# A change to a kernel

A Trainium2 kernel in raw Bass. Each change is traced through the code before it is run; then its result is given, and at the end why.

## The inputs

From the reference program:

~~~python
D_MODEL = 1024
BATCH = 1
SEQ = 512
DEPTH = 1
GRID_W = 64
CTX_LEN = 256
N_ADA = 6
DIFF_HEADS = 8
DIFF_DH = 64
Q_W = 2 * DIFF_HEADS * DIFF_DH
K_W = 2 * DIFF_HEADS * DIFF_DH
V_W = DIFF_HEADS * 2 * DIFF_DH
ATTN_OUT = V_W
Q_BLK = 128
ROPE_BASE = 10000.0
SGU_CHUNK = 128
SGU_GROUPS = 8
SGU_W = 1024
SGU_GROUP_W = SGU_W // SGU_GROUPS
Z_W = 2 * SGU_W
GATE_W = 2 * D_MODEL
IN_W = Q_W + K_W + V_W + Z_W + GATE_W
PEER_HEADS = 8
PEER_N_KEYS = 128
PEER_N_EXPERTS = PEER_N_KEYS * PEER_N_KEYS
PEER_TOPK = 16
PEER_PK_DIM = 128
PEER_Q_DIM = 2 * PEER_PK_DIM
PEER_BLK = 128
RMS_EPS = 1e-6
DEPTH_2 = 2
N_MIXERS = 2
RWKV_HEAD = 64
RWKV_HEADS = D_MODEL // RWKV_HEAD
DECAY_LORA = 64
AAA_LORA = 64
MV_LORA = 32
GATE_LORA = 160
GN_EPS = 64e-5
N_RWKV_BRANCHES = 6
ATT_HEADS = 16
QK_HEAD = 64
V_HEAD = 64
Q_LORA = 256
KV_LORA = 128
IDX_HEADS = 8
IDX_DIM = 64
TOPK_MAX = 256
Q_BLOCK = 128
DSA_IN = Q_LORA + KV_LORA + IDX_DIM + IDX_HEADS
REL_BUCKETS = 32
REL_MAX_DIST = 128
def setup_inputs(seed=0):
    out = dict(first_inputs(seed))
    for name, value in second_inputs(seed + 1).items():
        if name != "x":
            out[name + "_2"] = value
    return out
def setup_inputs(seed=0):
    import zlib
    import numpy as np
    out = dict(_drawn_inputs(seed))
    spreads = {}
    factors = {'g_pre_mix': 4.968,
     'g_post_mix': 6.045,
     'g_post_ffn': 8.0,
     'b_gate': 8.0,
     'lambda_q1': 4.087,
     'lambda_q2': 8.0,
     'lambda_k2': 3.921,
     'subln_g': 7.364,
     'sgu_ln_g': 7.849,
     'sgu_ln_b': 7.892,
     'sgu_b': 7.763,
     'rwkv_w1_2': 5.348,
     'rwkv_w2_2': 5.242,
     'rwkv_a0_2': 5.475,
     'rwkv_k_k_2': 8.0,
     'rwkv_k_a_2': 5.014,
     'rwkv_lnx_g_2': 8.0,
     'rwkv_lnx_b_2': 8.0,
     'dsa_q_norm_g_2': 8.0,
     'dsa_kv_norm_g_2': 8.0,
     'dsa_kidx_g_2': 8.0,
     'dsa_kidx_b_2': 8.0,
     'ffn_conv_b_2': 5.959}
    for name, (base, spread) in spreads.items():
        noise = np.random.default_rng([zlib.crc32(name.encode()), seed]).standard_normal(out[name].shape)
        drawn = base * np.exp(spread * noise) if base else spread * noise
        out[name] = __import__('jax').numpy.asarray(drawn.astype(out[name].dtype))
    for name, factor in factors.items():
        out[name] = (out[name] * factor).astype(out[name].dtype)
    return out
~~~

## The kernel

This version passes the check below. Parts that the changes do not touch are left out, as marked.

~~~python
from contextlib import ExitStack, contextmanager
import numpy as np
import concourse.bass as bass
from concourse import mybir
F32 = mybir.dt.float32
F32R = mybir.dt.float32r
U32 = mybir.dt.uint32
ALU = mybir.AluOpType
ACT = mybir.ActivationFunctionType
AX = mybir.AxisListType
P = 128
D = 1024
T = 512
CTX = 256
KD = D // P
TT = T // P
W = 512
HEADS = 16
DH = 64
LK = T + CTX
# ... lines 21 to 30 left out
def phase(nc, *names, also=()):
    with ExitStack() as ctx:
        sems = [ctx.enter_context(nc.semaphore(n, num=SEM_BASE + i)) for i, n in enumerate(names)]
        yield sems
        first = min([SEM_BASE, *(sem.num for sem in also)])
        nc.all_engine_barrier(sems_to_clear=range(first, SEM_BASE + len(names)))
def gather_semaphores(nc, ctx, table, slots):
    first = GATHER_BASE[table]
    return [ctx.enter_context(nc.semaphore(f"{table}{n}_rows_loaded", num=first + n)) for n in range(slots)]
class Steps:
    def __init__(self, eng, sem):
        self.eng, self.sem, self.n = eng, sem, 0
    def __call__(self, ins, wait=True):
        ins.then_inc(self.sem, 1)
# ... lines 45 to 49 left out
def tensors(nc, ctx):
    def sb(name, shape, dt=F32):
        return ctx.enter_context(nc.sbuf_tensor(name, shape, dt, allow_name_mangling=True))
    def ps(name, shape, dt=F32):
        return ctx.enter_context(nc.psum_tensor(name, shape, dt, allow_name_mangling=True))
    return sb, ps
def root_reciprocal(pool, steps, out, src, eps, mhalf):
    steps(pool.tensor_scalar(out, src, eps, None, ALU.add))
    return pool.tensor_tensor(out, out, mhalf, ALU.pow)
def over_partitions(row):
    return row.to_broadcast([P, row.shape[1]])
def product3(pe, out, left, right, start, stop):
    pe.matmul(out, left[0], right[0], start=start, stop=False)
    pe.matmul(out, left[0], right[1], start=False, stop=False)
    return pe.matmul(out, left[1], right[0], start=False, stop=stop)
def split_pair(nc, ctx, name, tokens=T):
    sb, _ = tensors(nc, ctx)
    return tuple(sb(f"{name}_{part}", [P, KD, tokens], F32R) for part in ("hi", "lo"))
def split_lo(dve, split, i, acc, hi_done, copied):
    cols = slice(i * P, (i + 1) * P)
    dve.wait_ge(hi_done, i + 1)
    dve.tensor_tensor(split[1][:, :, cols], acc[:, i % 2], split[0][:, :, cols].bitcast(F32), ALU.subtract).then_inc(copied, 1)
def diff_attention(nc, d, split, kept, kept_loaded):
    VH = 8
# ... lines 74 to 87 stand in the diff
        hold = sb("at_hold", [P, (TT + KT) * D + P])
        v = sb("at_v", [P, KT, D])
        qT = sb("at_qT", [P, KD, T])
        kT = sb("at_kT", [P, KD, LK])
        lam4 = sb("at_lam4", [P, 4, DH])
        lam = sb("at_lam", [P, 8])
        gs = sb("at_gs", [P, P])
        tmp = sb("at_tmp", [P, 2, DH])
        e = sb("at_e", [P, 2, 2, LK])
        a = sb("at_a", [P, 2, LK])
# ... lines 98 to 146 stand in the diff
                            rows = slice(DH * c, DH * c + DH)
                            lhs = qT[rows, h, i * P:(i + 1) * P]
                            pe.matmul(sc[:, c, 0:W], lhs, kT[rows, h, 0:W], start=True, stop=True)
                            pe.matmul(sc[:, c, W:LK], lhs, kT[rows, h, W:LK], start=True,
                                      stop=True).then_inc(scores_done, 1)
                    if 2 <= n <= N + 1:
                        m = n - 2
                        pe.wait_ge(probs_done, m + 1)
# ... lines 155 to 197 stand in the diff
                        for c in range(2):
# ... lines 199 to 229 stand in the diff
                step.wait()
                dve.sem_inc(lam_summed, 1)
# ... lines 232 to 238 stand in the diff
                    step(dve.scalar_tensor_tensor(rs[:, 1, m:m + 1], rs[:, 1, m:m + 1], lam[:, 5:6], st[:, m, 2:3],
                                                  ALU.mult, ALU.mult))
                    if m >= 2:
                        dve.wait_ge(probs_turned, m - 1)
# ... lines 243 to 278 stand in the diff
    U, V, GA, GS, Y = 3 * D, 4 * D, 5 * D, 6 * D, 0
    first_col = [V, V + W, U, U + W, D, D + W, 2 * D, 2 * D + W, 0, W, GA, GA + W, GS, GS + W, Y, Y + W]
    KV, Q = (4, 5, 6, 7), (8, 9)
    tiles = [6 if b in KV else 4 for b in range(NB)]
    before = [sum(tiles[:b]) for b in range(NB + 1)]
    bank_at = [before[b] + (2 + G if b > 4 else 0) + (2 * TT if b > Q[-1] else 0) for b in range(NB)]
    SUM = bank_at[4] + tiles[4]
    MIX, TURN = SUM + 2, bank_at[Q[-1]] + tiles[Q[-1]]
    copied_before = [sum(tiles[4:b]) for b in range(NB + 1)]
    stores = [b for b in range(NB) if b in KV + Q + (10, 11, 14, 15)]
    stored_before = {b: sum(tiles[c] for c in stores if c < b) for b in stores}
    with phase(nc, "r0_loaded", "r1_loaded", "r2_loaded", "r3_loaded", "r4_loaded", "r5_loaded", "r6_loaded", "r7_loaded",
               "s0_stored", "s1_stored", "s2_stored", "s3_stored", "s4_stored", "s5_stored", "s6_stored", "s7_stored",
               "small_loaded", "w_hi", "w_lo", "slice_used", "unit_done", "gelu_done", "averaged", "rooted", "v_done", "mixed",
               "gated", "turned", "hi_done", "lo_done", "copied", "ga_done", "gs_done", "rotated", "c_loaded", "silu_done",
               "x0_loaded", "x1_loaded", "x2_loaded", "x3_loaded", "x4_loaded", "x5_loaded",
               "a0_loaded", "a1_loaded", "a2_loaded", "a3_loaded", "a0_begun", "a1_begun", "a2_begun", "a3_begun", "squared", "row_rooted", "row_scaled", "row_turned", "row_out",
               "mod_summed", "mod_out", "mod_turned", "mod_added", "h_hi", "h_full", "h_lo",
               "m0_loaded", "m1_loaded", "m2_loaded", "m3_loaded", "added_up", "late_summed", "late_row", "late_stored",
               "pool_steps", "dve_steps") as (
            r0_loaded, r1_loaded, r2_loaded, r3_loaded, r4_loaded, r5_loaded, r6_loaded, r7_loaded,
            s0_stored, s1_stored, s2_stored, s3_stored, s4_stored, s5_stored, s6_stored, s7_stored,
            small_loaded, w_hi, w_lo, slice_used, unit_done, gelu_done, averaged, rooted, v_done, mixed,
            gated, turned, hi_done, lo_done, copied, ga_done, gs_done, rotated, c_loaded, silu_done,
            x0_loaded, x1_loaded, x2_loaded, x3_loaded, x4_loaded, x5_loaded,
            a0_loaded, a1_loaded, a2_loaded, a3_loaded, a0_begun, a1_begun, a2_begun, a3_begun, squared, row_rooted, row_scaled, row_turned, row_out,
            mod_summed, mod_out, mod_turned, mod_added, h_hi, h_full, h_lo,
            m0_loaded, m1_loaded, m2_loaded, m3_loaded, added_up, late_summed, late_row, late_stored,
            pool_steps, dve_steps), ExitStack() as ctx:
        sb, ps = tensors(nc, ctx)
        with ExitStack() as own:
            early, _ = tensors(nc, own)
            ada = [early("ip_ada", [P, 2, KD, W])]
        with ExitStack() as own:
# ... lines 313 to 316 left out
        with ExitStack() as own:
            early, _ = tensors(nc, own)
            rows = early("ip_rows", [P, XT, D])
            xT = early("ip_xT", [P, KD, LK])
        h = split_pair(nc, ctx, "ip_h", LK)
        with ExitStack() as own:
# ... lines 323 to 334 left out
        st = sb("ip_st", [P, TT, 2, 6])
        mv = sb("ip_mv", [P, TT, 2])
        rs = sb("ip_rs", [P, TT])
        mhalf = sb("ip_mhalf", [P, 1])
        ident = sb("ip_ident", [P, P])
        rope = sb("ip_rope", [P, 2, TT, DH])
# ... lines 341 to 348 left out
        ss = sb("ip_ss", [P, XT])
# ... lines 350 to 353 left out
        acc = ps("ip_acc", [P, 8, W])
        junk = stage[:, 0:2].rearrange("p a w -> p (a w)")
        gs = z[:, :, D:2 * D]
# ... lines 357 to 383 left out
        def used(eng, n):
            b, k = divmod(n, KD)
# ... lines 386 to 389 left out
        def cols(b):
            return slice(first_col[b] % D, first_col[b] % D + W)
        def row_turn(i):
            return acc[:, i % 2 * 2:i % 2 * 2 + 2, :].rearrange("p b w -> p (b w)").rearrange("p (k t) -> p k t", k=KD)
        def side(u):
            return slice(CTX, LK) if u == 0 else slice(0, CTX)
        turned_tiles = [(b, t) for b in (4, 5) for t in range(2, 6)] + [(b, t) for b in Q for t in range(TT)]
        with nc.Block() as block:
            @block.sync
            def _(sp):
                def load(n):
                    b, k = divmod(n, KD)
# ... lines 402 to 405 left out
                def store(b):
                    for t in range(tiles[b]):
                        n = stored_before[b] + t
                        rows = slice(t * P, (t + 1) * P)
# ... lines 410 to 420 left out
                def load_piece(j):
                    k, q = divmod(j, 4)
# ... lines 423 to 429 left out
                sp.dma_start(ident[:], d["ident"]).then_inc(c_loaded, 16)
                sp.dma_start(bcol[:], d["b_cols"]).then_inc(c_loaded, 16)
                sp.dma_start(gcol[:], d["g_cols"]).then_inc(c_loaded, 16)
                for n in range(AB):
                    for u in range(2):
                        half = slice(u * KD // 2, (u + 1) * KD // 2)
# ... lines 436 to 439 left out
                for b in range(NB + 2):
                    for k in range(KD):
# ... lines 442 to 448 left out
                        if n == NB * KD - 1:
# ... lines 450 to 452 left out
                            sp.dma_start(kept[2][:], d["ident"]).then_inc(kept_loaded[0], 16)
# ... lines 454 to 466 left out
            def _(pe):
                def product(b):
                    xh, xl = s if b >= 14 else h
                    start = 0 if b in KV or b >= 14 else CTX
                    for k in range(KD):
# ... lines 472 to 477 left out
                        for t in range(tiles[b]):
                            if k == 0:
                                free(pe, bank_at[b] + t)
                            tok = slice(start + t * P, start + (t + 1) * P)
# ... lines 482 to 503 left out
                def turn_rows(n):
                    pe.wait_ge(row_scaled, n + 1)
                    if n >= 2:
                        pe.wait_ge(row_out, n - 1)
                    for k in range(KD):
                        mm = pe.transpose(row_turn(n)[:, k, :], rows[:, row_order[n], k * P:(k + 1) * P], ident[:])
                    mm.then_inc(row_turned, 1)
# ... lines 511 to 519 left out
                for b in range(NB):
# ... lines 521 to 531 left out
                    if b == 4:
                        pe.wait_ge(small_loaded, 112)
# ... lines 534 to 538 left out
                    if b == Q[-1]:
                        pe.wait_ge(gated, G)
                        for i in range(TT):
# ... lines 542 to 545 left out
                            mm.then_inc(turned, 1)
            @block.scalar
            def _(act):
# ... lines 549 to 553 left out
                def scale_rows(n):
                    i = row_order[n]
                    act.wait_ge(row_rooted, n + 1)
                    act.activation(rows[:, i], rows[:, i], ACT.Copy, scale=rstd[:, i:i + 1]).then_inc(row_scaled, 1)
                def split_h(u, k):
                    act.activation(h[0][:, k, side(u)], xT[:, k, side(u)], ACT.Identity, bias=vec[:, k, u:u + 1],
                                   scale=gain[:, k, u:u + 1]).then_inc(h_hi, 1)
                act.wait_ge(c_loaded, 64)
                act.activation(cs[:], cc[:], ACT.Silu).then_inc(silu_done, 1)
                for n, i in enumerate(row_order):
                    act.wait_ge(x_loaded[i], 16)
                    if n:
                        act.wait_ge(squared, n)
                    act.activation(junk, rows[:, i], ACT.Square, scale=D ** -0.5, accum_out=ss[:, i:i + 1]).then_inc(squared, 1)
# ... lines 568 to 578 left out
                act.dma_start(ws[:], d["sgu_wT"]).then_inc(small_loaded, 16)
                act.dma_start(bs[:], d["sgu_bT"]).then_inc(small_loaded, 16)
                act.dma_start(gv[:], over_partitions(d["sgu_ln_g"])).then_inc(small_loaded, 16)
                act.dma_start(bv[:], over_partitions(d["sgu_ln_b"])).then_inc(small_loaded, 16)
                act.dma_start(bg[:], over_partitions(d["b_gate"])).then_inc(small_loaded, 16)
                act.dma_start(rope[:], d["rope"]).then_inc(small_loaded, 16)
                act.dma_start(late[:], d["b_late"]).then_inc(small_loaded, 16)
# ... lines 586 to 588 left out
                for b in range(NB):
# ... lines 590 to 597 left out
                    if b == Q[-1]:
                        act.wait_ge(late_stored, 16)
                        for i in range(TT):
                            act.wait_ge(turned, i + 1)
# ... lines 602 to 607 left out
                    if b in (12, 13):
                        for t in range(TT):
                            act.wait_ge(copied, copied_before[b] + t + 1)
                            act.activation(gs[:, t, cols(b)], gs[:, t, cols(b)], ACT.Sigmoid).then_inc(gs_done, 1)
            @block.gpsimd
            def _(pool):
                steps = Steps(pool, pool_steps)
                steps(pool.memset(mhalf[:], -0.5))
                steps(pool.memset(xhalf[:], -0.5))
                for n, i in enumerate(row_order):
                    pool.wait_ge(squared, n + 1)
                    root_reciprocal(pool, steps, rstd[:, i:i + 1], ss[:, i:i + 1], 1e-6, xhalf[:, i:i + 1]).then_inc(row_rooted, 1)
                for n in range(NB * KD):
                    pool.wait_ge(w_hi, n + 1)
                    pool.tensor_tensor(wl[:, n % RING], raw[:, n % RING], wh[:, n % RING].bitcast(F32),
                                       ALU.subtract).then_inc(w_lo, 1)
                    if n == 5 * KD - 1:
                        for i in range(TT):
                            pool.wait_ge(averaged, i + 1)
                            root_reciprocal(pool, steps, rs[:, i:i + 1], mv[:, i, 1:2], 1e-5, mhalf[:]).then_inc(rooted, 1)
            @block.vector
            def _(dve):
# ... lines 630 to 669 left out
                def lower_h(u, k):
# ... lines 671 to 674 left out
                    dve.tensor_tensor(h[1][:, k, side(u)], at, h[0][:, k, side(u)].bitcast(F32), ALU.subtract).then_inc(h_lo, 1)
# ... lines 676 to 701 left out
                dve.wait_ge(small_loaded, 112)
                for i in range(TT):
                    v = z[:, i, D:2 * D]
                    dve.wait_ge(gelu_done, TT + i + 1)
                    for half in range(2):
                        step(dve.bn_stats(st[:, i, half, :], v[:, half * W:(half + 1) * W]), wait=False)
                    step.wait()
                    dve.bn_aggr(mv[:, i, :], st[:, i].rearrange("p s c -> p (s c)")).then_inc(averaged, 1)
                for i in range(TT):
# ... lines 711 to 714 left out
                    dve.scalar_tensor_tensor(v, v, rs[:, i:i + 1], bv[:], ALU.mult, ALU.add).then_inc(v_done, 1)
# ... lines 716 to 728 left out
                for i in range(TT):
                    at = slice(i * P, (i + 1) * P)
                    dve.wait_ge(hi_done, i + 1)
                    dve.tensor_tensor(s[1][:, :, at], turn(i), s[0][:, :, at].bitcast(F32), ALU.subtract).then_inc(lo_done, 1)
# ... lines 733 to 738 left out
                for b in (14, 15):
                    for t in range(TT):
                        dve.wait_ge(unit_done, before[b] + t + 1)
                        dve.wait_ge(gs_done, (b - 14) * TT + t + 1)
                        dve.tensor_tensor(place(b, t), bank(bank_at[b] + t), gs[:, t, cols(b)], ALU.mult).then_inc(copied, 1)
def mix_and_query(nc, d, x, keys_in, keys_loaded):
    CR, QB = 16, 4
    with phase(nc, "a0_loaded", "a1_loaded", "a2_loaded", "a3_loaded", "o0_loaded", "o1_loaded", "c0_loaded", "c1_loaded", "c2_loaded",
# ... lines 747 to 755 left out
        sb, ps = tensors(nc, ctx)
        xh, xl = x
        xr = sb("mq_x", [P, D])
        rows = sb("mq_rows", [P, 2, D])
# ... lines 760 to 763 left out
        st = sb("mq_st", [P, TT, 4])
        mhalf = sb("mq_mhalf", [P, 1])
        ident = sb("mq_ident", [P, P])
# ... lines 767 to 808 left out
        with nc.Block() as block:
            @block.sync
            def _(sp):
# ... lines 812 to 881 left out
                for n in range(7, QB * TT):
                    store_q(n)
                    if n == 10:
                        sp.wait_ge(o_done, TT)
# ... lines 886 to 894 left out
            def _(pe):
# ... lines 896 to 910 left out
                def turn_rows(n, j):
                    pe.wait_ge(rows_ready, j + 1)
                    for k in range(KD):
                        mm = pe.transpose(turn(n)[:, k, :], rows[:, j % 2, k * P:(k + 1) * P], ident[:])
                    mm.then_inc(turned, 1)
# ... lines 916 to 978 left out
            def _(act):
# ... lines 980 to 982 left out
                def o_split(k):
                    act.wait_ge(o_loaded[k % 2], 16 * (k // 2 + 1))
                    act.activation(oh[:, k], raw[:, k % 2], ACT.Copy).then_inc(o_hi, 1)
# ... lines 986 to 996 left out
                def copy_hi(n, i, j):
                    act.wait_ge(turned, j + 1)
                    act.activation(xh[:, :, tok(i)], turn(n), ACT.Copy).then_inc(hi_done, 1)
                def square_y(i):
                    act.wait_ge(o_done, i + 1)
                    if i:
                        act.wait_ge(summed, 2 * i)
                    act.activation(halves(junk[:]), pair(O[i]), ACT.Square, scale=D ** -0.5,
                                   accum_out=st[:, i, 0:1]).then_inc(summed, 1)
                def square_x(i):
                    act.wait_ge(x_done, i + 1)
                    act.wait_ge(summed, 2 * i + 1)
                    act.activation(junk[:], xs[i][:], ACT.Square, scale=D ** -0.5, accum_out=st[:, i, 2:3]).then_inc(summed, 1)
# ... lines 1010 to 1064 left out
            def _(pool):
                steps = Steps(pool, pool_steps)
# ... lines 1067 to 1073 left out
                def root(i, at):
# ... lines 1075 to 1100 left out
            def _(dve):
                step = Steps(dve, dve_steps)
                def combine(i):
                    c = rows[:, i % 2]
                    dve.wait_ge(a_done, i + 1)
                    dve.wait_ge(gates_loaded, 32 * (i + 1))
                    if i >= 2:
                        dve.wait_ge(turned, i - 1)
                    step(dve.tensor_tensor(halves(c), pair(A[i]), halves(gates[:, 0]), ALU.mult))
                    dve.tensor_tensor(c, c, gates[:, 1], ALU.add).then_inc(rows_ready, 1)
                    dve.wait_ge(rows_ready, i + 1)
                    dve.sem_inc(combined, 1)
# ... lines 1113 to 1152 left out
PH = 8
TK = 16
NK = 128
HK = PH * TK
SEG = 2 * PH
# ... lines 1158 to 1171 left out
    sb, _ = tensors(nc, ctx)
# ... lines 1173 to 1179 left out
def expert_scores(nc, d, x, ut, ut_loaded, total, picked, weight, n_loaded, keyed, first):
# ... lines 1181 to 1192 left out
    with phase(nc, "u0_loaded", "u1_loaded", "u2_loaded", "u3_loaded", "u_hi", "u_lo", "h_done", "gelu_done",
# ... lines 1194 to 1205 left out
        sb, ps = tensors(nc, ctx)
        xh, xl = x
        hb = ps("ex_hb", [P, 2, T])
        with ExitStack() as own:
            sb, ps = tensors(nc, own)
            q = sb("ec_q", [P, 2, SEG, NK])
            junk = sb("ec_junk", [P, 2, NK])
            ss = sb("ec_ss", [P, TT, SEG])
            mhalf = sb("ec_mhalf", [P, SEG])
            keys = sb("ec_keys", [P, 2, NK])
            qT = sb("ec_qT", [P, SEG, P])
# ... lines 1217 to 1226 left out
            part = sb("ec_part", [P, 4, PH, TK], U32)
# ... lines 1228 to 1231 left out
            sc = ps("ec_sc", [P, SEG, NK])
        with ExitStack() as own:
            sb, ps = tensors(nc, own)
# ... lines 1235 to 1238 left out
        sb, ps = tensors(nc, ctx)
# ... lines 1240 to 1245 left out
        ident = sb("ec_ident", [P, P])
# ... lines 1247 to 1257 left out
        with nc.Block() as block:
# ... lines 1259 to 1264 left out
                def step(at, n):
                    sp.wait_ge(u_lo, at + 1)
                    load_u(at + SLOTS, n % SLOTS)
                    store(at - LATE, n - LATE)
# ... lines 1269 to 1364 left out
            def _(act):
# ... lines 1366 to 1375 left out
                def square(i):
                    act.wait_ge(loaded[i], 16)
                    for g in range(SEG):
                        if i * SEG + g >= 2:
                            act.wait_ge(squared, i * SEG + g - 1)
                        act.activation(junk[:, g % 2, :], q[:, i % 2, g, :], ACT.Square, scale=NK ** -0.5,
                                       accum_out=ss[:, i, g:g + 1]).then_inc(squared, 1)
# ... lines 1383 to 1476 left out
            def _(pool):
                steps = Steps(pool, pool_steps)
# ... lines 1479 to 1484 left out
                def root(i):
# ... lines 1486 to 1511 left out
            def _(dve):
# ... lines 1513 to 1558 left out
                def heads(rows):
# ... lines 1560 to 1647 left out
def expert_sums(nc, d, total, picked, weight, n_loaded, keyed, ready, next_in, next_loaded, rows_stored):
# ... lines 1649 to 1652 left out
    with phase(nc, "e0_loaded", "e1_loaded", "v0_loaded", "v1_loaded", "v_hi", "v_lo", "gated", "act_hi", "act_lo", "key_done",
# ... lines 1654 to 1658 left out
        sb, ps = tensors(nc, ctx)
# ... lines 1660 to 1669 left out
        ident = sb("jn_ident", [P, P])
        junk = sb("jn_junk", [P, 2, D])
        st = sb("jn_st", [P, TT, 2])
        mhalf = sb("jn_mhalf", [P, 1])
# ... lines 1674 to 1686 left out
        with nc.Block() as block:
# ... lines 1688 to 1754 left out
            def _(act):
# ... lines 1756 to 1768 left out
                def square(i):
                    if i:
                        act.wait_ge(out_done, i)
                    else:
                        act.wait_ge(summed, NK + 1)
                    if i >= 2:
                        act.wait_ge(squared, i - 1)
                    act.activation(junk[:, i % 2], y_row(i), ACT.Square, scale=D ** -0.5, accum_out=st[:, i, 0:1]).then_inc(squared, 1)
# ... lines 1777 to 1789 left out
            def _(pool):
                steps = Steps(pool, pool_steps)
# ... lines 1792 to 1842 left out
        sb, _ = tensors(nc, own)
# ... lines 1844 to 1854 left out
def projected_ffn(nc, d, x, w, n, x_in, x_out, first, onward=None, onward_loaded=None, bias_stored=None):
# ... lines 1856 to 1865 left out
    with phase(nc, "p0_loaded", "p1_loaded", "p2_loaded", "p3_loaded", "p_hi", "p_lo", "rows_loaded", "vec_loaded", "tile_done",
# ... lines 1867 to 1876 left out
        sb, ps = tensors(nc, ctx)
# ... lines 1878 to 1881 left out
        ident = sb("pf_ident", [P, P])
        st = sb("pf_st", [P, 2, TT, 2, 6])
        mv = sb("pf_mv", [P, 2, TT, 2])
        rs = sb("pf_rs", [P, 2, TT])
        mhalf = sb("pf_mhalf", [P, 2])
# ... lines 1887 to 1917 left out
        order = [b for half in (1, 0) for b in range(half * 4, half * 4 + 4)]
# ... lines 1919 to 1935 left out
        with nc.Block() as block:
# ... lines 1937 to 1985 left out
            def _(pe):
# ... lines 1987 to 1992 left out
                def turn_rows(i, ready, done):
                    pe.wait_ge(ready, i + 1)
                    for k in range(KD):
                        mm = pe.transpose(turn(i)[:, k, :], xr[:, i, k * P:(k + 1) * P], ident[:])
                    mm.then_inc(done, 1)
# ... lines 1998 to 2088 left out
            def _(act):
                def split(count, u):
                    act.wait_ge(w_loaded[u], count * 32)
                    act.activation(wh[:, u], raw[:, u], ACT.Copy).then_inc(w_hi, 1)
                def copy_hi(i):
                    act.wait_ge(turned, i + 1)
                    act.activation(xh[:, :, tok(i)], turn(i), ACT.Copy).then_inc(hi_done, 1)
# ... lines 2096 to 2106 left out
                with act.Fori(0, C // 2) as i:
                    for u in range(2):
                        act.wait_ge(h_done, i * 2 + u + 1)
                        for s in range(2):
                            act.wait_ge(up_done, i * 4 + 2 * u + s + 1)
                            ch = bass.ds(i * 2 + (u + s * C), 1)
                            act.activation(cv[:, u, s, :], up[:, u, s, :], ACT.Identity, bias=cb[:, ch],
                                           scale=cw[:, ch, 2]).then_inc(base_done, 1)
# ... lines 2115 to 2150 left out
            def _(pool):
                steps = Steps(pool, pool_steps)
                def split(b, u):
                    pool.wait_ge(w_hi, b + 1)
                    pool.tensor_tensor(wl[:, u], raw[:, u], wh[:, u].bitcast(F32), ALU.subtract).then_inc(w_lo, 1)
                def root(j, i, ready, done):
# ... lines 2157 to 2260 left out
RC = 64
NC_ = T // RC
LOG_DECAY = -float(np.exp(-0.5))
def rwkv_inputs(nc, d, given, low_loaded, rows_stored, carried, gates, stored, slot_loaded, masks_loaded):
# ... lines 2265 to 2267 left out
    with phase(nc, "small_loaded", "w0_loaded", "w1_loaded", "mixed", "low_done", "low_ready",
# ... lines 2269 to 2272 left out
        sb, ps = tensors(nc, ctx)
# ... lines 2274 to 2295 left out
        with nc.Block() as block:
# ... lines 2297 to 2382 left out
            def _(act):
# ... lines 2384 to 2393 left out
                with act.Fori(0, KD // 2) as i:
                    for u in range(2):
# ... lines 2396 to 2399 left out
                        for j, what in enumerate(ORDER):
                            act.wait_ge(bank_done, i * 12 + (6 * u + j + 1))
                            if what in (3, 4):
                                out = a5[:, u, what]
                                ins = act.activation(out, acc[:, j, :], ACT.Sigmoid, bias=w0[:, what - 3, q])
# ... lines 2405 to 2453 left out
                        def step(ins, wait=True):
                            nonlocal steps
                            ins.then_inc(dve_steps, 1)
                            steps += 1
                            if wait:
                                dve.wait_ge(dve_steps, base + steps)
# ... lines 2460 to 2523 left out
        sb, ps = tensors(nc, ctx)
        bonus, gate, norm = gates
        _, ar01, bk01, vT01, mask2, lmask, emask, eye, ident, _, _ = carried
# ... lines 2527 to 2562 left out
        heads = [slice(RC * c, RC * c + RC) for c in range(2)]
# ... lines 2564 to 2568 left out
        split = [(c, e, c ^ turn) for turn in range(2) for e in range(NC_) for c in range(2)]
# ... lines 2570 to 2908 left out
        sb, ps = tensors(nc, ctx)
# ... lines 2910 to 2921 left out
        heads = [slice(RC * c, RC * c + RC) for c in range(2)]
# ... lines 2923 to 3066 left out
        sb, _ = tensors(nc, ctx)
# ... lines 3068 to 3071 left out
AH = 16
# ... lines 3073 to 3082 left out
        sb, ps = tensors(nc, ctx)
# ... lines 3084 to 3119 left out
    N = AH * TT
# ... lines 3121 to 3125 left out
    def job(n):
        return n % AH, n // AH
# ... lines 3128 to 3135 left out
        sb, ps = tensors(nc, ctx)
        r = sb("ck_r", [P, 2, T])
        sc = sb("ck_sc", [P, TT, T])
        top = sb("ck_top", [P, 2, 8])
        tb = sb("sa_tb", [P, AH, T])
        ident = sb("sa_ident", [P, P])
# ... lines 3142 to 3145 left out
        st = sb("sa_st", [P, N, 2])
        rs = sb("sa_rs", [P, N])
        rows = sb("sa_rows", [P, TT, D])
# ... lines 3149 to 3311 left out
        sb, _ = tensors(nc, ctx)
        o = {"qT": sb("so_qT", [P, KD, T]), "kT": sb("so_kT", [P, KD, T]), "v": sb("so_v", [P, TT, D]),
             "qiT": sb("so_qiT", [P, IH // 2, T]), "kiT": sb("so_kiT", [P, T]), "wi": sb("so_wi", [P, TT, IH]),
             "am": sb("so_am", [P, TT, T])}
# ... lines 3316 to 3337 left out
        sb, _ = tensors(nc, ctx)
# ... lines 3339 to 3349 left out
        sb, _ = tensors(nc, own)
# ... lines 3351 to 3397 left out
    c = {"ident": np.eye(P, dtype=f), "iota": np.tile(np.arange(P, dtype=f), (P, 1))}
# ... lines 3399 to 3467 left out
~~~

## The check

Each version is built for the chip and then run in the instruction-level simulator with its race detector on. The run must end, and the outputs must be finite and agree with the reference within bounds. A version can fail by a data race, a semaphore race, a deadlock, NaN or inf, wrong values, a read of memory that it has not written, or a refusal by the build. The simulator fills memory that was never written with NaN and refuses most reads of bytes that still belong to an earlier tile.

## Change 1, to the kernel above

~~~diff
--- before.py
+++ after.py
@@ -74,14 +74,16 @@
     KT = LK // P
     SCALE = DH ** -0.5
     N = VH * TT
-    with phase(nc, "small_loaded", "turned", "turn_copied",
+    PAIRS = N // 2
+    TURN_LAG = 8
+    with phase(nc, "lam_loaded", "gain_loaded", "turned", "turn_copied",
                "lam_summed", "lam_exp", "turn_out", "v_loaded", "scores_done", "max_done", "exp_done",
-               "probs_done", "probs_turned", "probs_copied", "o_done", "o_copied", "squared", "rooted", "rows_done",
-               "o_turned", "o_hi", "o_out", "pool_steps", "dve_steps") as (
-            small_loaded, turned, turn_copied, lam_summed, lam_exp,
+               "probs_done", "probs_turned", "probs_copied", "o_done", "o_copied", "squared", "rows_done", "gain_ready",
+               "last_rooted", "last_rows_done", "q_turned", "q_out", "o_turned", "o_hi", "o_out", "pool_steps", "dve_steps") as (
+            lam_loaded, gain_loaded, turned, turn_copied, lam_summed, lam_exp,
             turn_out, v_loaded, scores_done, max_done, exp_done, probs_done, probs_turned, probs_copied,
-            o_done, o_copied, squared, rooted, rows_done, o_turned, o_hi, o_out, pool_steps,
-            dve_steps), ExitStack() as ctx:
+            o_done, o_copied, squared, rows_done, gain_ready, last_rooted, last_rows_done, q_turned, q_out, o_turned, o_hi, o_out,
+            pool_steps, dve_steps), ExitStack() as ctx:
         sb, ps = tensors(nc, ctx)
         q, k, ident = kept
         keys_kept, queries_kept = kept_loaded
@@ -98,49 +100,107 @@
         aT = sb("at_aT", [P, 2, LK])
         st = sb("at_st", [P, N, 4])
         rs = sb("at_rs", [P, 2, N])
-        mhalf = sb("at_mhalf", [P, VH])
+        mhalf = sb("at_mhalf", [P, 2])
         o = sb("at_o", [P, TT, D])
-        ss = sb("at_ss", [P, TT, VH])
+        ss = sb("at_ss", [P, N])
         sc = ps("at_sc", [P, 2, 1024])
-        tr = [ps("at_tr", [P, 1024]), ps("at_ops", [P, 1024])]
-        order = [("c", 0), ("c", 1), ("k", 0), ("k", 1), ("k", 2), ("k", 3), ("q", 0), ("q", 1), ("q", 2), ("q", 3)]
+        tr = ps("at_tr", [P, 1024])
+        ops = ps("at_ops", [P, W])
+        pairs = ps("at_pairs", [P, 2, 2, P])
+        order = [("c", 0), ("c", 1), ("k", 0), ("k", 1), ("k", 2), ("k", 3), ("q", 0)]
+        first_turns = 4
         def tile_of(what, i):
             if what == "q":
                 return q[:, i], qT[:, :, i * P:(i + 1) * P]
             j = i if what == "c" else 2 + i
             return k[:, j], kT[:, :, j * P:(j + 1) * P]
+        def turned_to(n, c):
+            if n % 4 < 2:
+                return sc[:, n % 4, c * P:(c + 1) * P]
+            if n % 4 == 2:
+                return tr[:, c * P:(c + 1) * P]
+            if c < 4:
+                return ops[:, c * P:(c + 1) * P]
+            return pairs[:, c // 2 % 2, c % 2, :]
         def turned_out(n):
-            return tr[n % 2][:].rearrange("p (k t) -> p k t", k=KD)
+            if n % 4 < 2:
+                return (sc[:, n % 4].rearrange("p (k t) -> p k t", k=KD), slice(0, KD)),
+            if n % 4 == 2:
+                return (tr[:].rearrange("p (k t) -> p k t", k=KD), slice(0, KD)),
+            return ((ops[:].rearrange("p (k t) -> p k t", k=4), slice(0, 4)),
+                    (pairs[:].rearrange("p u k t -> p (u k) t"), slice(4, KD)))
+        def job(n):
+            return divmod(n, VH)
+        def out_of(m):
+            return ops[:, (m % 2) * P:(m % 2 + 1) * P]
+        def query_pair(j):
+            return 1 + j // (VH // 2), j % (VH // 2)
+        def rows_pair(p):
+            i, g = divmod(p, VH // 2)
+            return [o[:, i, h * P:(h + 1) * P] for h in (2 * g, 2 * g + 1)]
+        def pair_at(p):
+            if p == PAIRS - 1:
+                return tr[:, 0:2 * P].rearrange("p (k t) -> p k t", k=2)
+            return pairs[:, 1]
+        def split_at(part, p):
+            i, g = divmod(p, VH // 2)
+            return split[part][:, 2 * g:2 * g + 2, i * P:(i + 1) * P]
         with nc.Block() as block:
             @block.sync
             def _(sp):
-                sp.dma_start(lam4[:], d["lambda4"].to_broadcast([P, 4 * DH])).then_inc(small_loaded, 16)
-                sp.dma_start(gs[:], over_partitions(d["subln_g"])).then_inc(small_loaded, 16)
+                sp.dma_start(lam4[:], d["lambda4"].to_broadcast([P, 4 * DH])).then_inc(lam_loaded, 16)
+                sp.dma_start(gs[:], over_partitions(d["subln_g"])).then_inc(gain_loaded, 16)
                 sp.dma_start(v[:], d["kv"].rearrange("(t p) n -> p t n", p=P)[:, :, D:2 * D]).then_inc(v_loaded, 16)
             @block.gpsimd
             def _(pool):
                 steps = Steps(pool, pool_steps)
                 steps(pool.memset(mhalf[:], -0.5))
-                for i in range(TT):
-                    pool.wait_ge(squared, N - TT + i + 1)
-                    root_reciprocal(pool, steps, ss[:, i], ss[:, i], 1e-6, mhalf[:]).then_inc(rooted, 1)
+                pool.wait_ge(gain_ready, 1)
+                for p in range(PAIRS):
+                    at = slice(2 * p, 2 * p + 2)
+                    pool.wait_ge(squared, 2 * p + 2)
+                    root = root_reciprocal(pool, steps, ss[:, at], ss[:, at], 1e-6, mhalf[:])
+                    if p == PAIRS - 1:
+                        root.then_inc(last_rooted, 1)
+                        continue
+                    steps(root)
+                    for u, rows in enumerate(rows_pair(p)):
+                        steps(pool.tensor_scalar(rows, rows, ss[:, 2 * p + u:2 * p + u + 1], None, ALU.mult))
+                        ins = pool.tensor_tensor(rows, rows, gs[:], ALU.mult)
+                    ins.then_inc(rows_done, 1)
             @block.tensor
             def _(pe):
+                def turn_queries(j):
+                    i, g = query_pair(j)
+                    for u in range(2):
+                        h = 2 * g + u
+                        mm = pe.transpose(pairs[:, 0, u, :], q[:, i, h * P:(h + 1) * P], ident[:])
+                    mm.then_inc(q_turned, 1)
+                def turn_rows(p):
+                    if p == PAIRS - 1:
+                        pe.wait_ge(last_rows_done, 1)
+                    else:
+                        pe.wait_ge(rows_done, p + 1)
+                    for u, rows in enumerate(rows_pair(p)):
+                        mm = pe.transpose(pair_at(p)[:, u], rows, ident[:])
+                    mm.then_inc(o_turned, 1)
                 pe.wait_ge(keys_kept, 32)
                 for n, (what, i) in enumerate(order):
                     if (what, i) == ("q", 0):
                         pe.wait_ge(queries_kept, 16)
-                    if n >= 2:
-                        pe.wait_ge((turn_copied, turn_out)[n % 2], n // 2)
+                    if n >= first_turns:
+                        pe.wait_ge((turn_copied, turn_out)[n % 2], (n - first_turns) // 2 + 1)
                     rows = tile_of(what, i)[0]
                     for c in range(KD):
-                        mm = pe.transpose(tr[n % 2][:, c * P:(c + 1) * P], rows[:, c * P:(c + 1) * P], ident[:])
+                        mm = pe.transpose(turned_to(n, c), rows[:, c * P:(c + 1) * P], ident[:])
                     mm.then_inc(turned, 1)
-                pe.wait_ge(turn_copied, len(order) // 2)
+                pe.wait_ge(turn_copied, (len(order) + 1) // 2)
                 pe.wait_ge(turn_out, len(order) // 2)
                 for n in range(N + 3):
                     if n < N:
-                        h, i = divmod(n, TT)
+                        i, h = job(n)
+                        if i and h % 2 == 0:
+                            pe.wait_ge(q_out, (n - VH) // 2 + 1)
                         for c in range(2):
                             if n:
                                 pe.wait_ge(exp_done, 2 * (n - 1) + c + 1)
@@ -155,43 +215,59 @@
                         if m:
                             pe.wait_ge(probs_copied, m)
                         for c in range(KT):
-                            mm = pe.transpose(tr[0][:, c * P:(c + 1) * P], a[:, m % 2, c * P:(c + 1) * P], ident[:])
+                            mm = pe.transpose(tr[:, c * P:(c + 1) * P], a[:, m % 2, c * P:(c + 1) * P], ident[:])
                         mm.then_inc(probs_turned, 1)
+                    if n % 2 == 0:
+                        j, p = n // 2, (n - TURN_LAG) // 2
+                        if j and j <= (N - VH) // 2:
+                            pe.wait_ge(q_out, j)
+                        if p > 0:
+                            pe.wait_ge(o_out, p)
+                        if j < (N - VH) // 2:
+                            if j == 0:
+                                pe.wait_ge(queries_kept, 16)
+                            turn_queries(j)
+                        if p >= 0:
+                            turn_rows(p)
                     if n == 3:
                         pe.wait_ge(v_loaded, 16)
                     if n >= 3:
                         m = n - 3
-                        h = m // TT
+                        h = job(m)[1]
                         pe.wait_ge(probs_copied, m + 1)
-                        if m >= 2:
-                            pe.wait_ge(o_copied, m - 1)
+                        if m:
+                            pe.wait_ge(o_copied, m)
                         for c in range(KT):
-                            mm = pe.matmul(tr[1][:, (m % 2) * W:(m % 2) * W + P], aT[:, m % 2, c * P:(c + 1) * P],
+                            mm = pe.matmul(out_of(m), aT[:, m % 2, c * P:(c + 1) * P],
                                            v[:, c, h * P:(h + 1) * P], start=(c == 0), stop=(c == KT - 1))
                         mm.then_inc(o_done, 1)
-                pe.wait_ge(o_copied, N)
-                for i in range(TT):
-                    pe.wait_ge(rows_done, i + 1)
-                    if i >= 2:
-                        pe.wait_ge(o_out, i - 1)
-                    for c in range(KD):
-                        mm = pe.transpose(tr[i % 2][:, c * P:(c + 1) * P], o[:, i, c * P:(c + 1) * P], ident[:])
-                    mm.then_inc(o_turned, 1)
+                for p in range((N + 2 - TURN_LAG) // 2 + 1, PAIRS):
+                    if p < PAIRS - 1:
+                        pe.wait_ge(o_out, p)
+                    turn_rows(p)
             @block.scalar
             def _(act):
                 def square(m):
-                    h, i = divmod(m, TT)
+                    i, h = job(m)
                     act.wait_ge(o_copied, m + 1)
                     act.activation(q[:, i, h * P:(h + 1) * P], o[:, i, h * P:(h + 1) * P], ACT.Square, scale=P ** -0.5,
-                                   accum_out=ss[:, i, h:h + 1]).then_inc(squared, 1)
+                                   accum_out=ss[:, m:m + 1]).then_inc(squared, 1)
+                def copy_queries(j):
+                    i, g = query_pair(j)
+                    act.wait_ge(q_turned, j + 1)
+                    act.activation(qT[:, 2 * g:2 * g + 2, i * P:(i + 1) * P], pairs[:, 0], ACT.Copy, scale=-SCALE).then_inc(q_out, 1)
+                def copy_hi(p):
+                    act.wait_ge(o_turned, p + 1)
+                    act.activation(split_at(0, p), pair_at(p), ACT.Copy).then_inc(o_hi, 1)
                 for n in range(0, len(order), 2):
                     what, i = order[n]
                     act.wait_ge(turned, n + 1)
-                    act.activation(tile_of(what, i)[1], turned_out(n), ACT.Copy,
-                                   scale=-SCALE if what == "q" else 1.0).then_inc(turn_copied, 1)
+                    for at, heads in turned_out(n):
+                        ins = act.activation(tile_of(what, i)[1][:, heads], at, ACT.Copy, scale=-SCALE if what == "q" else 1.0)
+                    ins.then_inc(turn_copied, 1)
                 act.wait_ge(lam_summed, 1)
                 act.activation(lam[:, 2:4], lam[:, 0:2], ACT.Exp).then_inc(lam_exp, 1)
-                for n in range(N + 2):
+                for n in range(N + 3):
                     if n < N:
                         if n >= 2:
                             act.wait_ge(probs_done, n - 1)
@@ -199,31 +275,32 @@
                             act.wait_ge(max_done, 2 * n + c + 1)
                             act.activation(e[:, n % 2, c], sc[:, c, 0:LK], ACT.Exp, bias=st[:, n, c:c + 1], scale=-1.0,
                                            accum_out=st[:, n, 2 + c:3 + c]).then_inc(exp_done, 1)
-                    if n >= 2:
+                    if 2 <= n <= N + 1:
                         m = n - 2
                         act.wait_ge(probs_turned, m + 1)
                         if m >= 2:
                             act.wait_ge(o_done, m - 1)
-                        act.activation(aT[:, m % 2], tr[0][:, 0:LK], ACT.Copy).then_inc(probs_copied, 1)
-                    if n >= 6:
-                        square(n - 6)
-                for m in range(N - 4, N):
-                    square(m)
-                for i in range(TT):
-                    act.wait_ge(o_turned, i + 1)
-                    act.activation(split[0][:, :, i * P:(i + 1) * P], tr[i % 2][:].rearrange("p (k t) -> p k t", k=KD),
-                                   ACT.Copy).then_inc(o_hi, 1)
+                        act.activation(aT[:, m % 2], tr[:, 0:LK], ACT.Copy).then_inc(probs_copied, 1)
+                    if n % 2 == 0:
+                        if n // 2 < (N - VH) // 2:
+                            copy_queries(n // 2)
+                        if n >= TURN_LAG:
+                            copy_hi((n - TURN_LAG) // 2)
+                    if n >= 4:
+                        square(n - 4)
+                square(N - 1)
+                for p in range((N + 2 - TURN_LAG) // 2 + 1, PAIRS):
+                    copy_hi(p)
             @block.vector
             def _(dve):
                 step = Steps(dve, dve_steps)
                 for n in range(1, len(order), 2):
                     what, i = order[n]
                     dve.wait_ge(turned, n + 1)
-                    if what == "q":
-                        dve.tensor_scalar(tile_of(what, i)[1], turned_out(n), -SCALE, None, ALU.mult).then_inc(turn_out, 1)
-                    else:
-                        dve.tensor_copy(tile_of(what, i)[1], turned_out(n)).then_inc(turn_out, 1)
-                dve.wait_ge(small_loaded, 32)
+                    for at, heads in turned_out(n):
+                        ins = dve.tensor_copy(tile_of(what, i)[1][:, heads], at)
+                    ins.then_inc(turn_out, 1)
+                dve.wait_ge(lam_loaded, 16)
                 for c in range(2):
                     step(dve.tensor_tensor_reduce(tmp[:, c], lam4[:, 2 * c], lam4[:, 2 * c + 1], 1.0, 0.0,
                                                   ALU.mult, ALU.add, lam[:, c:c + 1]), wait=False)
@@ -232,7 +309,8 @@
                 dve.wait_ge(lam_exp, 1)
                 step(dve.tensor_tensor(lam[:, 4:5], lam[:, 3:4], lam[:, 2:3], ALU.subtract))
                 step(dve.tensor_scalar(lam[:, 5:6], lam[:, 4:5], -0.2, None, ALU.add))
-                step(dve.tensor_scalar(gs[:], gs[:], 0.8, None, ALU.mult))
+                dve.wait_ge(gain_loaded, 16)
+                dve.tensor_scalar(gs[:], gs[:], 0.8, None, ALU.mult).then_inc(gain_ready, 1)
                 def combine(m):
                     dve.wait_ge(exp_done, 2 * m + 2)
                     step(dve.reciprocal(rs[:, :, m], st[:, m, 2:4]))
@@ -243,36 +321,30 @@
                     dve.scalar_tensor_tensor(a[:, m % 2], e[:, m % 2, 1], rs[:, 1, m:m + 1], e[:, m % 2, 0], ALU.mult,
                                              ALU.add).then_inc(probs_done, 1)
                 def copy_o(m):
-                    h, i = divmod(m, TT)
+                    i, h = job(m)
                     dve.wait_ge(o_done, m + 1)
-                    dve.tensor_scalar(o[:, i, h * P:(h + 1) * P], tr[1][:, (m % 2) * W:(m % 2) * W + P],
-                                      rs[:, 0, m:m + 1], None, ALU.mult).then_inc(o_copied, 1)
-                for n in range(N):
-                    for c in range(2):
-                        dve.wait_ge(scores_done, 2 * n + c + 1)
-                        dve.tensor_reduce(st[:, n, c:c + 1], sc[:, c, 0:LK], AX.X, ALU.min).then_inc(max_done, 1)
-                    if n:
+                    dve.tensor_scalar(o[:, i, h * P:(h + 1) * P], out_of(m), rs[:, 0, m:m + 1], None, ALU.mult).then_inc(o_copied, 1)
+                def rest(p):
+                    dve.wait_ge(o_hi, p + 1)
+                    dve.tensor_tensor(split_at(1, p), pair_at(p), split_at(0, p).bitcast(F32), ALU.subtract).then_inc(o_out, 1)
+                for n in range(N + 3):
+                    if n < N:
+                        for c in range(2):
+                            dve.wait_ge(scores_done, 2 * n + c + 1)
+                            dve.tensor_reduce(st[:, n, c:c + 1], sc[:, c, 0:LK], AX.X, ALU.min).then_inc(max_done, 1)
+                    if 1 <= n <= N:
                         combine(n - 1)
-                    if n >= 4:
-                        copy_o(n - 4)
-                def rest(i):
-                    at = slice(i * P, (i + 1) * P)
-                    dve.wait_ge(o_hi, i + 1)
-                    dve.tensor_tensor(split[1][:, :, at], tr[i % 2][:].rearrange("p (k t) -> p k t", k=KD),
-                                      split[0][:, :, at].bitcast(F32), ALU.subtract).then_inc(o_out, 1)
-                combine(N - 1)
-                for m in range(N - 4, N):
-                    copy_o(m)
-                dve.wait_ge(o_copied, N)
-                for i in range(TT):
-                    dve.wait_ge(rooted, i + 1)
-                    for h in range(VH):
-                        rows = o[:, i, h * P:(h + 1) * P]
-                        ins = dve.scalar_tensor_tensor(rows, rows, ss[:, i, h:h + 1], gs[:], ALU.mult, ALU.mult)
-                    ins.then_inc(rows_done, 1)
-                    if i:
-                        rest(i - 1)
-                rest(TT - 1)
+                    if n >= 3:
+                        copy_o(n - 3)
+                    if n % 2 == 0 and n >= TURN_LAG:
+                        rest((n - TURN_LAG) // 2)
+                dve.wait_ge(last_rooted, 1)
+                dve.wait_ge(gain_ready, 1)
+                for u, rows in enumerate(rows_pair(PAIRS - 1)):
+                    ins = dve.scalar_tensor_tensor(rows, rows, ss[:, N - 2 + u:N - 1 + u], gs[:], ALU.mult, ALU.mult)
+                ins.then_inc(last_rows_done, 1)
+                for p in range((N + 2 - TURN_LAG) // 2 + 1, PAIRS):
+                    rest(p)
 def input_products(nc, d, kept, kept_loaded):
     RING, NB, G = 8, 16, 8
     XT, AB, LP = LK // P, 4, 4
~~~

### Trace

1. Hunks, with N = 32, VH = 8, TT = 4, KT = 6, LK = 768, PAIRS = 16, TURN_LAG = 8.
- Hunk 1: `small_loaded` splits into `lam_loaded`, `gain_loaded`; `rooted` goes; `gain_ready`, `last_rooted`, `last_rows_done`, `q_turned`, `q_out` arrive.
- Hunk 2: `ss` becomes [P, N]; PSUM becomes `sc`, `tr`, `ops`, `pairs`; seven first turns over four places; jobs run `i, h`; Pool scales rows in pairs.
- Hunk 3: PE turns queries into `pairs[:, 0]`, rows into `pairs[:, 1]` inside the loop; `out_of(m)` lies in `ops`; ScalarE gains `copy_queries`, `copy_hi`.
- Hunk 4: ScalarE loop runs to N + 2; `square(n - 4)`.
- Hunk 5: `gs` scaling signals `gain_ready`.
- Hunk 6: VectorE loop with `rest(p)`; last pair scaled on VectorE.

2. PSUM space: `sc` 8 KiB, `tr` 4 KiB, `ops` 2 KiB, `pairs` 4 x 128 x 4 = 2 KiB. Sum 8192 + 4096 + 2048 + 2048 = 16384 bytes, exactly the 16 KiB per partition. `pairs[:, 0]` and `pairs[:, 1]` share one bank, as do both `out_of` halves. The Trainium skill, "PSUM — Partial Sum Buffer", states that two engines on one bank and quadrant at once collide, even at disjoint columns and even both reading. So each bank needs a total order.

3. First turns. n = 0, 1 go to `sc[:, 0]`, `sc[:, 1]`; n = 2 to `tr`; n = 3 to `ops` (c < 4) and `pairs[:, 0, 0], [0, 1], [1, 0], [1, 1]` for c = 4..7, matching `"p (u k) t"` and heads 4..8. n = 4 waits `turn_copied` 1 (ScalarE's n = 0), n = 5 waits `turn_out` 1, n = 6 waits `turn_copied` 2 (n = 2, `tr`). Final waits: `turn_copied` 4 (n = 0, 2, 4, 6), `turn_out` 3 (n = 1, 3, 5). The only "q" tile is n = 6, on ScalarE with `-SCALE`; dropping the VectorE branch loses nothing. At n = 3 VectorE issues two copies and increments on the second; the PSUM page gives the VectorE queue as strict FIFO, and the two write different heads of `kT`.

4. Bank `ops`. PE writes `out_of(m)` after `o_copied` m, so `copy_o(m - 1)` has left the bank; `copy_o(m)` waits `o_done` m + 1. `start=(c == 0)` clears bits, not data, and only one group is open. Closed.

5. Bank `pairs`, PE side. At even n, j = n/2, p = j - 4. PE waits `q_out` j for 1 <= j <= 12 and `o_out` p for p > 0, then writes queries j (j < 12) and rows p. n = 0: queries 0 only. n = 8: waits `q_out` 4, writes queries 4, then rows 0 after `rows_done` 1. n = 10: waits `q_out` 5, `o_out` 1. n = 24: waits `q_out` 12, `o_out` 8, rows only. Earlier readers are done before new writes start.

6. Bank `pairs`, readers within one trip. Does a reader start while PE is still writing the bank? `copy_queries(j)` waits only `act.wait_ge(q_turned, j + 1)`. `q_turned` is incremented by the second query transpose. PE then runs `turn_rows(p)`: `pe.wait_ge(rows_done, p + 1)` and two transposes into `pairs[:, 1]`, the same bank and all four quadrants. At n = 8, ScalarE's `copy_queries(4)` reads `pairs[:, 0]` after `q_turned` 5. ScalarE's other waits in that trip before the read: `probs_done` 7, `max_done` 17 and 18, `probs_turned` 7, `o_done` 5. `o_done` 5 comes from m = 4, PE trip 7; `probs_turned` 7 from PE trip 8 ahead of the queries. `o_turned` 1 is awaited only in `copy_hi(0)`, after the read. PE's `turn_rows(0)` waits for no `q_out` 5. Nothing orders the PE write of `pairs[:, 1]` against the ScalarE read of `pairs[:, 0]`.

7. Is the overlap kept apart by timing? `rows_done` 1 needs `squared` 2, from `square(1)` in ScalarE trip 5, then Pool's short chain. PE trip 8 first waits `exp_done` 15 and 16, ScalarE trip 7, so `rows_done` 1 has usually arrived. The row transposes then follow the query transposes directly. ScalarE still has the exps of trip 8 and the `aT` copy before `copy_queries(4)`, and the `aT` copy of 768 columns starts only after `probs_turned` 7, so in time the four short transposes likely finish first. That is timing, not an order; if Pool is late, the writes fall onto the read. The same gap stands at n = 8, 10, ..., 22.

8. `rest(p)` waits `o_hi` p + 1; `copy_hi(p)` follows `copy_queries(j)` on ScalarE, so VectorE's read comes after both ScalarE reads of that trip. `copy_queries(j + 1)` needs `q_turned` j + 2, which PE issues after `o_out` p + 1. Ordered.

9. Query data. `query_pair(j)`: j = 0 gives tile 1, heads 0, 1; j = 11 gives tile 3, heads 6, 7. Scores at n = 8 wait `q_out` 1; n = 30 waits `q_out` 12. Odd h shares the pair. `square(m)` overwrites `q[:, i, h]` as scratch: m = 8 (tile 1, head 0) runs in trip 12, long after `copy_queries(0)` on the same engine saw `q_turned` 1; m = 31 follows j = 11. Tile 0 was turned at the start. No query is lost.

10. Pool. For p it waits `squared` 2p + 2, so the square has read `o` before Pool scales it. `steps` waits after the root and after each `tensor_scalar`. The u = 0 `tensor_tensor` carries no increment; `rows_done` rides on u = 1's. Each core handles its own partitions in order and completion needs all eight cores. Operands are SBUF only; `mhalf` [P, 2] matches `ss[:, at]`. `gs` is read after `gain_ready`. Values equal `rows * ss * gs`, and `ss[:, 2p + u]` is job m = 8i + 2g + u.

11. Tail. In-loop p runs 0..13 (n = 34); the tail starts at 26 // 2 + 1 = 14. p = 14 waits `o_out` 14. p = 15 writes `tr[:, 0:256]`; the last `aT` copy gave `probs_copied` 32, awaited by PE at n = 34. `last_rows_done` needs `last_rooted`, which needs `square(31)`, after `o_copied` 32 from VectorE trip 34.

12. Deadlock. PE trip 8 needs `squared` 2 (ScalarE trip 5, `o_copied` 2, VectorE trip 4). VectorE trip n `copy_o(n - 3)` needs PE trip n's matmul, which waits `o_copied` n - 3 (VectorE trip n - 1), `probs_copied` n - 2 (ScalarE trip n - 1), `o_out` p (VectorE trip n - 2). Trip 34's `turn_rows(13)` needs `squared` 28, ScalarE trip 31. Every wait points to an earlier trip or an earlier point; no cycle. The wait on `e[:, m % 2, 0]` lines 243 onward is unchanged context.

13. Weighing. Space fits, counts balance, values match, and every byte-level dependence is closed by a wait. One gap remains: step 6, PE writing `pairs[:, 1]` unordered against ScalarE reading `pairs[:, 0]` in one bank, first at n = 8. The addresses are disjoint, and by step 7 the two may not meet in time, so detection depends on ordering being checked per bank. The care taken elsewhere, such as `o_copied` m for `ops`, guards by bank, and this pair lacks it. The forecast is a PSUM bank conflict at n = 8, with a pass as the next likeliest result.

Verdict before the run: it fails with a data race (chance of passing: 50 in 100).

### Result

The version failed with a data race.

~~~text
PsumBankConflict: PSUM bank conflict (core 0): Activation READ(at_pairs_4045) and the earlier PE WRITE(at_pairs_4045) both use PSUM bank 7, partitions 0-31, and nothing orders them: the earlier instruction is PE instruction #2048 and engine Activation is only synchronized with PE instructions through #2046.
Prior Instruction I-4456 :  PE Matmult out=[dt.float32@at_pairs_4045_set+384:[[512, 128], [1, 128]]] in=[dt.float32@at_ident_56_set:[[128, 128], [1, 128]], dt.float32@at_o_4040_set+128:[[4096, 128], [1, 128]]] start_tensor_calc=True stop_tensor_calc=True is_transpose=True tile_size=(128, 128) tile_position=(0, 0)  update:S[o_turned]++1
Current Instruction I-5194 : ACT Activation wait:S[q_turned]>=5 out=[dt.float32@at_qT_4028_set+256:[[4096, 128], [512, 2], [1, 128]]] in=[dt.float32@at_pairs_4045_set:[[512, 128], [1, 256]], 0, -0.125, 0] func=ActivationFunctionType.Copy  update:S[q_out]++1
~~~

## Trying a fix

Step 6 found it. The ScalarE read waiting `q_turned` >= 5 is `copy_queries(4)`; the PE write updating `o_turned` is `turn_rows(0)`, #2048, while ScalarE knows PE through #2046. Both use bank 7. ScalarE has to await the same trip's `o_turned` before reading.

~~~diff
--- before.py
+++ after.py
@@ -256,4 +256,6 @@
                     i, g = query_pair(j)
                     act.wait_ge(q_turned, j + 1)
+                    if j >= TURN_LAG // 2:
+                        act.wait_ge(o_turned, j - TURN_LAG // 2 + 1)
                     act.activation(qT[:, 2 * g:2 * g + 2, i * P:(i + 1) * P], pairs[:, 0], ACT.Copy, scale=-SCALE).then_inc(q_out, 1)
                 def copy_hi(p):
~~~

For j = 4 to 11 the new count runs 1 to 8, exactly the pair PE turns in that trip, so no row write remains beside the query read. `copy_hi` already awaits the same count right afterwards. `turn_rows(p)` needs `squared` 2p + 2, from ScalarE three trips earlier, and `q_out` only from the previous pair, so no cycle arises. The remaining risk is a second fault in the rewritten Pool or tail code that this conflict hid. Chance of passing: 87 in 100.

The patched version passed the check.

The run confirms that the wait closes the conflict without a deadlock or a second fault; the patched version was not run on a chip. The patch cures the fault at `copy_queries` 4 to 11. It gives up the overlap of the query copy with the same trip's row transposes. For j = 4 to 11, a wait for `q_out` j + 1 on PE, between `turn_queries(j)` and `turn_rows(p)`, would order the two the other way round; this was not run. From j = 12 on, that wait could never be met, because `q_out` ends at 12.

## Why change 1 failed

The rule of the Trainium skill, "PSUM — Partial Sum Buffer", decides the case: two engines may not use one bank and quadrant at once, even at different addresses. Before the change no query copy met a row transpose: the queries were turned ahead of the loop, the rows after it. A chip would be harmed when the accesses overlap: that page reports error 1004 and wrong data for colliding reads (not run on a chip).

The trace in hindsight. Step 6 decided it, from printed lines. Two small slips did not affect the verdict. Step 1 puts the ScalarE loop bound in hunk 4, but `for n in range(N + 3):` stands at the end of hunk 3. Step 12 speaks of a wait on `e[:, m % 2, 0]`, but that line is the `scalar_tensor_tensor` that reads `e`; the waits that guard `e` are `dve.wait_ge(exp_done, 2 * m + 2)` and `act.wait_ge(probs_done, n - 1)`. The result settles step 13's doubt, "detection depends on ordering being checked per bank": the check judges by synchronization per bank and quadrant, so the timing estimate of step 7, which was a guess, carried no weight and a chance of 50 was too high. Step 10 rested on the left-out body of `Steps` for its waits. The trace named no second fault, and the patched version met none.

To carry over. When a change packs two PSUM regions into one bank, check every pair of accesses to that bank by two different engines that share a quadrant, whichever columns they use. One of the two must be ordered after the other, in either direction: the reader may wait for the write, or the writer for the read. A wait for the write of the reader's own columns does not order a later write to the other columns, and a likely gap in time is not an order.
